# A change to a kernel

A Trainium2 kernel in Tile. Each change is traced through the code before it is run; then its result is given, and at the end why.

## The inputs

From the reference program:

~~~python
D_MODEL = 1024
BATCH = 1
SEQ = 128
DEPTH = 2
DEC_BATCH = 1
DEC_SEQ = 512
PAST_LEN = 128
GRID_W = 64
HEAD_DIM = 64
A_HEADS = 8
A_DK = HEAD_DIM
A_DV = HEAD_DIM
A_W = A_HEADS * A_DV
CONV_K = 5
CHUNK = 64
B_HEADS = 8
B_KV = 2
C_HEADS = 8
C_KV = 2
WINDOW = 128
QBLOCK = 128
D_FF = 4 * D_MODEL
ROPE_THETA = 10000.0
EPS = 1e-6
IN_SIZES = (3 * A_W, A_W, 2 * A_HEADS, 2 * A_HEADS,
            B_HEADS * HEAD_DIM, B_KV * HEAD_DIM, B_KV * HEAD_DIM,
            C_HEADS * HEAD_DIM, C_KV * HEAD_DIM, C_KV * HEAD_DIM, 3 * D_MODEL)
IN_COLS = sum(IN_SIZES)
kernel_name = "hybrid_flow_prefix_gdn_gqa_swa"
~~~

The reference program's inputs, by name, type and shape:

~~~text
x_prompt: float32 [1, 128, 1024]
x_sample: float32 [1, 512, 1024]
cache_k_glob: float32 [1, 2, 128, 2, 64]
cache_v_glob: float32 [1, 2, 128, 2, 64]
cache_k_win: float32 [1, 2, 128, 2, 64]
cache_v_win: float32 [1, 2, 128, 2, 64]
state_delta: float32 [1, 2, 2, 8, 64, 64]
c: float32 [1, 1024]
c_ctx: float32 [1024]
w_mod: float32 [2, 1024, 6144]
b_mod: float32 [2, 6144]
ln1: float32 [2, 1024]
ln2: float32 [2, 1024]
w_in: float32 [2, 1024, 6688]
conv_qkv: float32 [2, 5, 1536]
a_log: float32 [2, 2, 8]
dt_bias: float32 [2, 2, 8]
a_norm: float32 [2, 64]
qk_norm: float32 [2, 4, 64]
sink: float32 [2, 8]
w_br_a: float32 [2, 512, 1024]
w_br_b: float32 [2, 512, 1024]
w_br_c: float32 [2, 512, 1024]
w_o: float32 [2, 1024, 1024]
w_ff1: float32 [2, 1024, 4096]
w_ff2: float32 [2, 4096, 1024]
~~~

## The kernel

This version passes the check below. Parts that the changes do not touch are left out, as marked.

~~~python
from contextlib import ExitStack
import numpy as np
import concourse.bass as bass
import concourse.tile as tile
from concourse import mybir
from concourse._compat import with_exitstack
F32 = mybir.dt.float32
F32R = mybir.dt.float32r
BF16 = mybir.dt.bfloat16
U32 = mybir.dt.uint32
AF = mybir.ActivationFunctionType
ALU = mybir.AluOpType
AX = mybir.AxisListType
P = 128
DM = 1024
NT = 640
NL = 512
HALF = 320
DEPTH = 2
DFF = 4096
KC = 8
EPS = 1e-6
NEG = -1e30
C_ID, C_TRF, C_TRB, C_ONE, C_T64, C_I64, C_SEL, C_QM = 0, 128, 256, 384, 512, 640, 704, 706
C_N = 708
M_GDN, M_BND, M_N = 0, 192, 448
R_ALOG, R_DT, R_QKN, R_SNK = 0, 16, 32, 288
R_N = 296
SLOT = (0, 1, 3, 4, 5)
S_CACHE = 2
A_LN = [2.0 / (2 * i + 1) for i in range(9)]
def bc(ap, axis, n):
    a = ap.unsqueeze(axis)
    shape = list(a.shape)
    shape[axis] = n
    return a.broadcast_to(shape)
@with_exitstack
def kernel_body(ctx: ExitStack, tc: tile.TileContext, d: dict, dbg: dict | None = None):
    nc = tc.nc
    PE, ACT, DVE, POOL = nc.tensor, nc.scalar, nc.vector, nc.gpsimd
    def pool(name, side="left", bufs=1):
        return tc.tile_pool(name=name, bufs=bufs, side=side, reuse_waits="tile")
    cp = ctx.enter_context(tc.tile_pool(name="cp", bufs=1))
    wp = ctx.enter_context(tc.tile_pool(name="wp", bufs=3))
    psum = {}
    def psum_phase(name, **tags):
        if psum:
            psum["stk"].close()
        psum["stk"] = ExitStack()
        psum["pool"] = psum["stk"].enter_context(
            tc.tile_pool(name=name, bufs=1, space=bass.MemoryType.PSUM, reuse_waits="tile"))
        psum["tags"] = tags
    ctx.callback(lambda: psum["stk"].close())
    dp = ctx.enter_context(tc.tile_pool(name="dp", bufs=1, space=bass.MemoryType.DRAM))
    def dump(name, ap):
        if dbg is not None and name in dbg:
            nc.sync.dma_start(out=dbg[name], in_=ap)
    def bank(shape, tag="m", dt=F32):
        return psum["pool"].tile(shape, dt, name=tag, tag=tag, bufs=psum["tags"][tag])
# ... lines 60 to 63 left out
    MUL, ADD, SUB = ALU.mult, ALU.add, ALU.subtract
    cst = cp.tile([P, C_N], F32, name="cst")
# ... lines 66 to 73 left out
    identb = cp.tile([P, P], BF16, name="identb")
    DVE.tensor_copy(identb, ident)
    mraw = wp.tile([P, M_N], F32, name="wraw", tag="wraw", bufs=3)
    nc.sync.dma_start(out=mraw, in_=d["msk"])
    mskb = cp.tile([P, 3, 64], BF16, name="mskb")
    DVE.tensor_copy(mskb, mraw[:, M_GDN:M_GDN + 192].rearrange("p (d i) -> p d i", d=3))
    bandb = cp.tile([P, 2, P], BF16, name="bandb")
    DVE.tensor_copy(bandb, mraw[:, M_BND:M_BND + 256].rearrange("p (d i) -> p d i", d=2))
    ones1 = cp.tile([P, 1], F32, name="ones1")
    DVE.memset(ones1, 1.0)
    mhalf = cp.tile([P, 16], F32, name="mhalf")
    DVE.memset(mhalf, -0.5)
    def low():
        return tc.high_priority(offset=-4000)
    def split(hi, lo, src, lo_eng=None):
        ACT.copy(hi, src)
        (lo_eng or DVE).tensor_tensor(out=lo, in0=src, in1=hi.bitcast(F32), op=SUB)
    def load_w(src, pl, bufs, lo_eng=None):
        n, c = src.shape[1], src.shape[2]
        raw = wp.tile([P, n, c], F32, name="wraw", tag="wraw", bufs=3)
        wh = pl.tile([P, n, c], F32R, name="wh", tag="wh", bufs=bufs)
        wl = pl.tile([P, n, c], F32R, name="wl", tag="wl", bufs=bufs)
        nc.sync.dma_start(out=raw, in_=src)
        split(wh, wl, raw, lo_eng or POOL)
        return wh, wl
    def mm3(ps, wh, wl, xh, xl, first, last):
        PE.matmul(ps, lhsT=wh, rhs=xh, start=first, stop=False)
        PE.matmul(ps, lhsT=wh, rhs=xl, start=False, stop=False)
        PE.matmul(ps, lhsT=wl, rhs=xh, start=False, stop=last)
    def wcols(w, n, a=0, b=P):
        return [w[0][:, k, a:b] for k in range(n)], [w[1][:, k, a:b] for k in range(n)]
    def gemm_fm(w, xh, xl, half, tag="gm"):
        wh, wl = w
        ps = bank([P, HALF], tag)
        s = slice(half * HALF, half * HALF + HALF)
        n = len(wh)
        for k in range(n):
            mm3(ps, wh[k], wl[k], xh[:, k, s], xl[:, k, s], k == 0, k == n - 1)
        return ps
    def powm(out, in_):
        ptt(out=out, in0=in_, in1=mhalf[:, :in_.shape[1]], op=ALU.pow)
    def tanh_half(out, in_):
        ACT.activation(out, in_, AF.Tanh, scale=0.5)
    cc = cp.tile([P, KC, 2], F32, name="cc")
    nc.sync.dma_start(out=cc, in_=d["cc"])
    cth = cp.tile([P, KC, 2], F32, name="cth")
    tanh_half(cth, cc)
    csil = cp.tile([P, KC, 32], F32, name="csil")
# ... lines 122 to 125 left out
    for l in range(DEPTH):
        L = {}
        L["mod"] = cp.tile([P, 48, 2], F32, name=f"mod{l}")
        L["A"] = cp.tile([P, 2, KC, 2], F32, name=f"A{l}")
        L["g1h"] = cp.tile([P, KC, 2], F32, name=f"g1h{l}")
        lay.append(L)
    def mod_unit(l, u):
        L = lay[l]
        ps = bank([P, P], "m")
        for k2 in range(4):
            raw = wp.tile([P, 2, 512], F32, name="wraw", tag="wraw", bufs=3)
# ... lines 137 to 141 left out
        sb = wp.tile([P, P], F32, name="modsb", tag="modsb", bufs=2)
# ... lines 143 to 154 left out
    SEGS = {0: [(0, HALF, 0)], 1: [(HALF, NL, 0), (NL, NT, 1)]}
    GRPS = {0: [(0, 128), (128, 256), (256, 320)], 1: [(320, 384), (384, 512), (512, 640)]}
    def norm(l, n, half, x, hh, hl, npool):
        L = lay[l]
        t0, t1 = half * HALF, half * HALF + HALF
        sh = L["mod"][:, (0 if n == 0 else 24):(8 if n == 0 else 32)]
        acc = npool.tile([P, HALF], F32, name="nacc", tag="nacc", bufs=2)
        for k in range(KC):
            if k == 0:
                ACT.activation(acc, x[:, k, t0:t1], AF.Square)
            else:
                sq = npool.tile([P, HALF], F32, name="nsq", tag="nsq", bufs=2)
# ... lines 167 to 169 left out
        var = npool.tile([P, 3], F32, name="nvar", tag="nvar", bufs=2)
# ... lines 171 to 175 left out
        rstd = npool.tile([P, 3], F32, name="nrstd", tag="nrstd", bufs=2)
# ... lines 177 to 181 left out
        for k in range(KC):
            tmp = npool.tile([P, HALF], F32, name="ntmp", tag="ntmp", bufs=3)
# ... lines 184 to 189 left out
    x_spill = dp.tile([P, KC, NT], F32, name="x_spill")
    a_spill = dp.tile([4, P, NT], F32, name="a_spill")
    t_spill = dp.tile([6, 5, P, 256], F32, name="t_spill")
    g_spill = dp.tile([24, P, NT], F32, name="g_spill")
    hp_ = ctx.enter_context(tc.tile_pool(name="hp", bufs=1, side="right"))
    xpool = ExitStack()
    xp = xpool.enter_context(pool("xp0", "right"))
    x = xp.tile([P, KC, NT], F32, name="x")
# ... lines 198 to 200 left out
    def load_params(l, names):
        shapes = {"b_mod": [P, 48], "ln": [P, 2, KC], "rows": [P, R_N], "conv": [P, 12, 5], "an": [P, 1]}
        for n in names:
            lay[l][n] = cp.tile(shapes[n], F32, name=f"{n}{l}", tag=n, bufs=1 if n == "rows" else 2)
            nc.sync.dma_start(out=lay[l][n], in_=d[n][l])
    psum_phase("ps_in", gm=2, m=4)
    for l in range(DEPTH):
        L = lay[l]
# ... lines 209 to 213 left out
        hh = hp_.tile([P, KC, NT], F32R, name="hh", tag="hh")
        hl = hp_.tile([P, KC, NT], F32R, name="hl", tag="hl")
# ... lines 216 to 225 left out
        def gemm_tm(pieces, t, ps):
            sl = slice(t * P, t * P + P)
            for k in range(KC):
                w = pieces[k // 4]
                PE.matmul(ps, lhsT=hh[:, k, sl], rhs=w[0][:, k % 4], start=(k == 0), stop=False)
                PE.matmul(ps, lhsT=hl[:, k, sl], rhs=w[0][:, k % 4], start=False, stop=False)
                PE.matmul(ps, lhsT=hh[:, k, sl], rhs=w[1][:, k % 4], start=False, stop=(k == KC - 1))
        WB, NG = 3, 8
        GB = dict(cb=2, fraw=2, fgt=2, tm=6, gss=2, grs=2, sv=4, Y=2, wm=5, bb=5, qe=5, op=5)
        psum_phase(f"ps_gd{l}", gm=2, s2=1, m=4)
        gd = ExitStack()
        gp = gd.enter_context(pool(f"gd{l}", "left"))
        def gtile(shape, tag, dt=F32):
            return gp.tile(shape, dt, name=tag, tag=tag, bufs=GB.get(tag, 1))
        def gdn_feat(hp):
            sk = gtile([P, 3, 642], "sk")
            for i in range(3):
                cb = gtile([P, 646], "cb")
                for a, b in ((0, 2), (514, 516), (644, 646)):
                    POOL.memset(cb[:, a:b], 0.0)
                w = wcols(load_w(d["w_fm"][l, hp * 3 + i], gp, WB), KC)
                for half in range(2):
                    ps = gemm_fm(w, hh, hl, half)
                    if half == 0:
                        ACT.copy(cb[:, 2:322], ps)
                    else:
                        ACT.copy(cb[:, 322:514], ps[:, 0:192])
                        ACT.copy(cb[:, 516:644], ps[:, 192:320])
                acc = sk[:, i]
                ci = (4 + hp, hp, 8 + hp)[i]
                ACT.mul(acc, cb[:, 0:642], L["conv"][:, ci, 0:1])
                for j in range(1, 5):
                    stt(out=acc, in0=cb[:, j:j + 642], scalar=L["conv"][:, ci, j:j + 1], in1=acc, op0=MUL, op1=ADD)
                th = gtile([P, 642], "so")
                tanh_half(th, acc)
                stt(out=acc, in0=th, scalar=1.0, in1=acc, op0=ADD, op1=MUL)
            return sk
        def tm_unit(blk):
            pieces = [load_w(d["w_tm"][l, blk, i], gp, WB) for i in range(2)]
            for t in range(5):
                ps = bank([P, 256], "gm")
                with low():
                    gemm_tm(pieces, t, ps)
                raw = gtile([P, 256], "fraw")
                ACT.copy(raw, ps)
                nc.sync.dma_start(out=t_spill[blk, t], in_=raw)
        def gate_unit(j):
            w = wcols(load_w(d["w_fm"][l, 16 + j], gp, WB), KC)
            gt = gtile([P, NT], "fgt")
            for half in range(2):
                s = slice(half * HALF, half * HALF + HALF)
                with low():
                    ps = gemm_fm(w, hh, hl, half)
                tanh_half(gt[:, s], ps)
            nc.sync.dma_start(out=g_spill[j], in_=gt)
# ... lines 281 to 283 left out
        if l == 0:
            mods = [(0.5, mod_unit, (i // 12, i % 12)) for i in range(4, 24)]
            step = len(units) / len(mods)
            for i, u in enumerate(mods):
                units.insert(i + int((i + 1) * step), u)
        total = sum(u[0] for u in units)
        credit = [0.0]
        def fill(share):
            credit[0] += share * total
            while units and credit[0] >= units[0][0] - 1e-6:
                n, f, a = units.pop(0)
                credit[0] -= n
                f(*a)
        sk0 = gdn_feat(0)
        ba = gtile([P, 5, 32], "ba")
        wba = load_w(d["w_ba"][l], gp, WB)
        for t in range(5):
            ps = bank([P, 32], "gm")
            sl = slice(t * P, t * P + P)
            for k in range(KC):
                PE.matmul(ps, lhsT=hh[:, k, sl], rhs=wba[0][:, k], start=(k == 0), stop=False)
                PE.matmul(ps, lhsT=hl[:, k, sl], rhs=wba[0][:, k], start=False, stop=False)
                PE.matmul(ps, lhsT=hh[:, k, sl], rhs=wba[1][:, k], start=False, stop=(k == KC - 1))
            ACT.copy(ba[:, t], ps)
        X = gtile([P, 2, 2, 5, 8], "ee")
        bar = ba.rearrange("p t (a d h) -> p a d t h", a=2, d=2)
        ts(out=X[:, 0], in0=bar[:, 0], scalar1=-1.0, scalar2=None, op0=MUL)
        dtr = row[:, R_DT:R_DT + 16].rearrange("p (d h) -> p d h", d=2)
        tt(out=X[:, 1], in0=bar[:, 1], in1=bc(dtr, 2, 5), op=ADD)
        Xf = X.rearrange("p a d t h -> p (a d t h)")
        sa, su, sz, s2 = (gtile([P, 160], n) for n in ("kgb", "qeg", "kq", "gi"))
        sp = gtile([P, 2, 2, 5, 8], "rm")
        spf = sp.rearrange("p a d t h -> p (a d t h)")
        ACT.activation(sa, Xf, AF.Abs)
        ACT.activation(su, sa, AF.Exp, scale=-1.0)
        ts(out=sa, in0=su, scalar1=2.0, scalar2=None, op0=ADD)
        DVE.reciprocal(out=sa, in_=sa)
        tt(out=sz, in0=su, in1=sa, op=MUL)
        tt(out=s2, in0=sz, in1=sz, op=MUL)
        ts(out=sa, in0=s2, scalar1=A_LN[8], scalar2=None, op0=MUL)
        for i in range(7, 0, -1):
            stt(out=sa, in0=sa, scalar=A_LN[i], in1=s2, op0=ADD, op1=MUL)
# ... lines 326 to 329 left out
        lnb = gtile([P, 2, 5, 8], "lnb")
        ts(out=lnb, in0=sp[:, 0], scalar1=-1.0, scalar2=None, op0=MUL)
        g = gtile([P, 2, 5, 8], "g")
        for dd in range(2):
# ... lines 334 to 337 left out
        for dd in range(2):
            gr = g[:, dd].rearrange("p t h -> p (t h)")
            PE.matmul(pgc[:, 0, dd], lhsT=tri[dd], rhs=gr, start=True, stop=True)
            PE.matmul(pgc[:, 1, dd], lhsT=onesc, rhs=gr, start=True, stop=True)
            for c in range(2):
                PE.matmul(gs[64 * dd:64 * dd + 64, c], lhsT=onesc[:, 64 * c:64 * c + 64], rhs=gr,
                          start=True, stop=True)
        gc = gtile([P, 2, 5, 8], "gc")
        DVE.tensor_copy(gc.rearrange("p d t h -> p d (t h)"), pgc[:, 0])
        c3 = gtile([P, 3, 5, 8], "c3")
        tt(out=c3[:, 0:2], in0=gc, in1=lnb, op=SUB)
        ts(out=c3[:, 2], in0=gc[:, 1], scalar1=-1.0, scalar2=None, op0=MUL)
        kbe = gtile([P, 2, 5, 8], "kbe")
        tt(out=kbe.rearrange("p d t h -> p d (t h)"), in0=pgc[:, 1],
# ... lines 352 to 358 left out
        for i in range(2):
            stt(out=neg[:, i], in0=nd, scalar=qmask[:, i:i + 1], in1=eg[:, 1], op0=MUL, op1=ADD)
        ts(out=neg, in0=neg, scalar1=-1.0, scalar2=None, op0=MUL)
        egs = gtile([P, 2, 5, 8], "egs")
        ACT.activation(egs.rearrange("p c t h -> p c (t h)"), gs, AF.Exp)
        stA = gtile([P, 8, 64], "stA")
        nc.sync.dma_start(out=stA, in_=d["state"][l])
        cnt = [0, 0]
        def gdn_prep(hp, t, sk, stg):
            off = t * P if t < 4 else 514
            h2 = slice(2 * hp, 2 * hp + 2)
            ptm = bank([P, 3, P], "m")
            for i in range(3):
                PE.transpose(ptm[:, i], sk[:, i, off:off + P], ident)
            tm = gtile([P, 3, 2, 64], "tm")
            sq = gtile([P, 4, 64], "gsq")
            kq4 = ptm[:, 0:2].rearrange("p a (h e) -> p (a h) e", h=2)
            ACT.activation(sq, kq4, AF.Square)
            ss = gtile([P, 4], "gss")
            DVE.tensor_reduce(out=ss, in_=sq, axis=AX.X, op=ADD)
            POOL.tensor_scalar(out=ss[:, 0:2], in0=ss[:, 0:2], scalar1=4 * EPS, scalar2=1.0, op0=ADD, op1=MUL)
            POOL.tensor_scalar(out=ss[:, 2:4], in0=ss[:, 2:4], scalar1=4 * EPS, scalar2=64.0, op0=ADD, op1=MUL)
            rs = gtile([P, 4], "grs")
            powm(rs, ss)
            tt(out=tm[:, 1:3].rearrange("p a h e -> p (a h) e"), in0=kq4, in1=bc(rs, 2, 64), op=MUL)
            ACT.mul(tm[:, 0].rearrange("p h e -> p (h e)"), ptm[:, 2], 0.5)
            pkq = bank([P, 2, P], "m")
            for i in range(2):
                PE.transpose(pkq[:, i], tm[:, 1 + i].rearrange("p h e -> p (h e)"), ident)
            kq = gtile([P, 2, P], "kq")
            ACT.copy(kq, pkq)
            rm = gtile([P, 3, 2, 64], "rm")
            lb = gtile([P, 2, 64], "rlb")
            ptt(out=rm[:, 0:2], in0=bc(g[:, :, t, h2], 3, 64), in1=bc(t64, 2, 2), op=MUL)
            ptt(out=lb, in0=bc(lnb[:, 1, t, h2], 2, 64), in1=bc(i64, 1, 2), op=MUL)
            ptt(out=rm[:, 2], in0=lb, in1=rm[:, 1], op=SUB)
            pgr = bank([P, 3, 2, 64], "m")
            PE.matmul(pgr, lhsT=onesc, rhs=rm, start=True, stop=False)
            PE.matmul(pgr, lhsT=identb, rhs=bc(mskb, 2, 2), start=False, stop=True)
            ee = gtile([P, 3, 2, 64], "ee")
            tt(out=ee, in0=pgr, in1=bc(c3[:, :, t, h2], 3, 64), op=SUB)
            ACT.activation(ee, ee, AF.Exp)
            pk = bank([P, 2, 512], "s2")
            for h in range(2):
                for c in range(2):
                    PE.matmul(pk[64 * c:64 * c + 64, h, 0:128], lhsT=kq[64 * h:64 * h + 64, 0, 64 * c:64 * c + 64],
                              rhs=kq[64 * h:64 * h + 64, :, 64 * c:64 * c + 64], start=True, stop=True)
            LB, AB = lbd[cnt[0] % NLB], abd[cnt[0] % NLB]
            cnt[0] += 1
            for q in range(4):
                s = slice(32 * q, 32 * q + 32)
                a, b = 32 * (q % 2), 32 * (1 - q % 2)
                so = slice(32 * (q ^ 1), 32 * (q ^ 1) + 32)
                tt(out=stg[s, 4 * t:4 * t + 4].rearrange("p (k h) i -> p k h i", k=2),
                   in0=bc(pk[s, :, a:a + 32], 1, 2), in1=ee[s, 0:3:2, :, a:a + 32], op=MUL)
                tt(out=LB[s, :, so], in0=pk[s, :, b:b + 32], in1=ee[s, q % 2, :, b:b + 32], op=MUL)
            for c in range(2):
                s = slice(64 * c, 64 * c + 64)
                tt(out=AB[s, :, s].rearrange("p (d h) i -> p d h i", d=2), in0=bc(pk[s, :, 64:128], 1, 2),
                   in1=ee[s, 0:2], op=MUL)
            return dict(tm=tm, LB=LB, AB=AB)
        def gdn_solve(stg):
            W = gtile([P, 32, 32], "sv")
            XX = gtile([P, 32, 32], "sv")
            tmp = gtile([P, 256], "stmp")
            DVE.transpose(out=W.rearrange("p i j -> p (i j)"), in_=stg.rearrange("p u i -> p i u"))
            POOL.memset(XX, 0.0)
            POOL.memset(XX.rearrange("p a b -> p (a b)")[:, 0:1024:33], 1.0)
            for s in range(31):
                n, m = 31 - s, s + 1
                tv = tmp[:, 0:n * m].rearrange("p (a b) -> p a b", a=n)
                tt(out=tv, in0=bc(W[:, s + 1:32, s], 2, m), in1=bc(XX[:, s, 0:m], 1, n), op=MUL)
                tt(out=XX[:, s + 1:32, 0:m], in0=XX[:, s + 1:32, 0:m], in1=tv, op=SUB)
            da = gtile([P, 32, 32], "sv")
            db = gtile([P, 32, 32], "sv")
            DVE.transpose(out=da.rearrange("p u r -> p r u"), in_=XX.rearrange("p r c -> p (r c)"))
            DVE.transpose(out=db.rearrange("p u c -> p c u"), in_=XX.rearrange("p r c -> p c r"))
            return da, db
        def gdn_post(hp, t, pr, da, db):
            i = cnt[1] % NBD
            cnt[1] += 1
            D1, D2 = dbd[2 * i], dbd[2 * i + 1]
            tm, LB, AB = pr["tm"], pr["LB"], pr["AB"]
            h2 = slice(2 * hp, 2 * hp + 2)
            for q in range(4):
                s = slice(32 * q, 32 * q + 32)
                fa, fb = da[s, 4 * t:4 * t + 2], db[s, 4 * t + 2:4 * t + 4]
                POOL.tensor_copy(D1[s, :, s], fb if q % 2 else fa)
                ACT.copy(D2[s, :, s], fa if q % 2 else fb)
            kgb = gtile([P, 2, 2, 64], "kgb")
            qeg = gtile([P, 2, 2, 64], "qeg")
            ptt(out=kgb, in0=bc(tm[:, 1], 1, 2), in1=bc(kbe[:, :, t, h2], 3, 64), op=MUL)
            ptt(out=qeg.rearrange("p h d e -> p d h e"), in0=bc(tm[:, 2], 1, 2), in1=bc(eg[:, :, t, h2], 3, 64), op=MUL)
            tt(out=tm[:, 2], in0=tm[:, 1], in1=bc(neg[:, 0, t, h2], 2, 64), op=MUL)
            tt(out=tm[:, 1], in0=tm[:, 1], in1=bc(neg[:, 1, t, h2], 2, 64), op=MUL)
            Y = gtile([P, 4, P], "Y")
            pz = bank([P, 2, P], "m")
            for h in range(2):
                PE.matmul(pz[:, h], lhsT=D1[:, h], rhs=tm[:, 0:3:2, h], start=True, stop=True)
            ACT.copy(Y.rearrange("p (d h) e -> p d (h e)", d=2), bc(pz.rearrange("p h e -> p (h e)"), 1, 2))
            pv = bank([P, 2, 2, 64], "m")
            for h in range(2):
                PE.matmul(pv[:, h], lhsT=LB[:, h], rhs=Y[:, h], start=True, stop=True)
            r2 = gtile([P, 2, 2, 64], "r2")
            tt(out=r2, in0=tm[:, 0:2].rearrange("p s h e -> p h s e"), in1=pv, op=SUB)
            py = bank([P, 2, P], "m")
            for h in range(2):
                PE.matmul(py[:, h], lhsT=D2[:, h], rhs=r2[:, h].rearrange("p s e -> p (s e)"), start=True, stop=True)
            for dd in range(2):
                DVE.copy_predicated(Y[:, 2 * dd:2 * dd + 2].rearrange("p h e -> p (h e)"),
                                    qmask[:, 1 - dd:2 - dd].bitcast(U32).broadcast_to([P, 256]),
                                    py.rearrange("p h e -> p (h e)"))
            def yv(u):
                return Y[:, u, 0:64]
            def yw(u):
                return Y[:, u, 64:128]
            wm = gtile([P, 2, 2, 64], "wm")
            bb = gtile([P, 2, 2, 64], "bb")
            gi = gtile([P, 2, 2, 64], "gi")
            ptt(out=gi, in0=bc(egs[:, :, t, h2], 3, 64), in1=bc(bc(i64, 1, 2), 1, 2), op=MUL)
            for c in range(2):
                s = slice(64 * c, 64 * c + 64)
                pwb = bank([P, 2, 2, 64], "m")
                for h in range(2):
                    for dd in range(2):
                        u = dd * 2 + h
                        o = slice(64 * dd, 64 * dd + 64)
                        PE.matmul(pwb[o, 0, h], lhsT=yw(u)[s], rhs=kgb[s, dd, h], start=True, stop=True)
                    for dd in range(2):
                        u = dd * 2 + h
                        o = slice(64 * dd, 64 * dd + 64)
                        PE.matmul(pwb[o, 1, h], lhsT=kgb[s, dd, h], rhs=yv(u)[s], start=True, stop=True)
                tt(out=wm[:, c], in0=pwb[:, 0], in1=gi[:, c], op=ADD)
                ACT.copy(bb[:, c], pwb[:, 1])
            pq = bank([P, 2, P], "m")
            for h in range(2):
                PE.matmul(pq[:, h], lhsT=qeg[:, h].rearrange("p d e -> p (d e)"), rhs=ident, is_transpose=True,
                          start=True, stop=False, skip_group_check=True)
                for dd in range(2):
                    u = dd * 2 + h
                    PE.matmul(pq[64 * dd:64 * dd + 64, h], lhsT=yw(u), rhs=AB[:, u], start=False, stop=True,
                              skip_group_check=True)
            qe = gtile([P, 2, P], "qe")
            ACT.copy(qe, pq)
            po = bank([P, P], "m")
            for dd in range(2):
                for h in range(2):
                    u = dd * 2 + h
                    PE.matmul(po[64 * h:64 * h + 64], lhsT=yv(u), rhs=AB[:, u], start=(dd == 0), stop=(dd == 1))
            op_ = gtile([P, P], "op")
            ACT.copy(op_, po)
            return dict(wm=wm, bb=bb, qe=qe, op=op_)
        def gdn_scan(hp, post, oh):
            H = gtile([P, 10, 2, 64], "H")
            Hf = gtile([P, 2, 64], "Hf")
            h2 = slice(2 * hp, 2 * hp + 2)
            POOL.tensor_copy(H[0:64, 0], stA[0:64, h2])
            POOL.tensor_copy(H[64:128, 7], stA[64:128, h2])
            POOL.memset(H[0:64, 8], 0.0)
            POOL.memset(H[64:128, 9], 0.0)
            def step(cf, cb_, of, ob):
                ps = bank([P, 2, 64], "m")
                for h in range(2):
                    for dd, c in ((0, cf), (1, cb_)):
                        s = slice(64 * dd, 64 * dd + 64)
                        PE.matmul(ps[s, h], lhsT=post[c // 2]["wm"][s, c % 2, h], rhs=H[s, c, h],
                                  start=True, stop=True)
                for dd, c, o in ((0, cf, of), (1, cb_, ob)):
                    s = slice(64 * dd, 64 * dd + 64)
                    tt(out=o[s], in0=ps[s], in1=post[c // 2]["bb"][s, c % 2], op=ADD)
            for n in range(7):
                step(n, 7 - n, H[:, n + 1], H[:, 6 - n])
            step(8, 9, H[:, 9], H[:, 8])
            step(9, 8, Hf, Hf)
            nc.sync.dma_start(out=d["o_state"][l, :, h2], in_=Hf)
            for t in range(5):
                ps = bank([P, P], "m")
                for c in range(2):
                    for h in range(2):
                        PE.matmul(ps[64 * h:64 * h + 64, 64 * c:64 * c + 64], lhsT=H[:, 2 * t + c, h],
                                  rhs=post[t]["qe"][:, h, 64 * c:64 * c + 64], start=True, stop=True)
                tt(out=oh[:, t * P:t * P + P], in0=ps, in1=post[t]["op"], op=ADD)
        def gdn_out(hp, oh):
            w = wcols(load_w(d["w_fm"][l, 12 + hp], gp, WB), KC)
            zz = gtile([P, NT], "zz")
            for half in range(2):
                s = slice(half * HALF, half * HALF + HALF)
                ps = gemm_fm(w, hh, hl, half)
                zt = gtile([P, HALF], "zh")
                tanh_half(zt, ps)
                stt(out=zz[:, s], in0=zt, scalar=1.0, in1=ps, op0=ADD, op1=MUL)
            so = gtile([P, NT], "so")
            ACT.activation(so, oh, AF.Square)
            pst = bank([P, 5, 2], "m")
            for t in range(5):
                for c in range(2):
                    PE.matmul(pst[64 * c:64 * c + 64, t], lhsT=so[:, t * P + 64 * c:t * P + 64 * c + 64], rhs=sel2,
                              start=True, stop=True)
            vr = gtile([P, 10], "vr")
            ts(out=vr, in0=pst.rearrange("p t h -> p (t h)"), scalar1=4.0 / 64, scalar2=4 * EPS, op0=MUL, op1=ADD)
            rv = gtile([P, 5, 2], "rv")
            powm(rv.rearrange("p t h -> p (t h)"), vr)
            stt(out=zz, in0=oh, scalar=L["an"][:, 0:1], in1=zz, op0=MUL, op1=MUL)
            pb = bank([P, 4, P], "m")
            pb2 = bank([P, P], "m")
            for t in range(5):
                for h in range(2):
                    o = slice(64 * h, 64 * h + 64)
                    PE.matmul(pb[o, t] if t < 4 else pb2[o], lhsT=rv[:, t, h:h + 1].broadcast_to([P, 64]), rhs=ident,
                              start=True, stop=True)
            tt(out=zz[:, 0:NL], in0=zz[:, 0:NL], in1=pb.rearrange("p t i -> p (t i)"), op=MUL)
            tt(out=zz[:, NL:NT], in0=zz[:, NL:NT], in1=pb2, op=MUL)
            nc.sync.dma_start(out=a_spill[hp], in_=zz)
        NBD, NLB = 2, 5
        lbd = [gtile([P, 2, P], f"lbd{i}") for i in range(NLB)]
        dbd = [gtile([P, 2, P], f"dbd{i}") for i in range(2 * NBD)]
        abd = [gtile([P, 4, P], f"abd{i}") for i in range(NLB)]
        for z in lbd + dbd + abd:
            POOL.memset(z, 0.0)
        def new_stg():
            stg = gtile([P, 32, 32], "sv")
            POOL.memset(stg[:, 20:32], 0.0)
            return stg
        stg = new_stg()
        prep = []
        for t in range(5):
            prep.append(gdn_prep(0, t, sk0, stg))
            fill(0.03)
        dab = gdn_solve(stg)
        for hp in range(4):
            if hp < 3:
                sk, stg = gdn_feat(hp + 1), new_stg()
            nprep, post = [], []
            for t in range(5):
                post.append(gdn_post(hp, t, prep[t], *dab))
                fill(0.03)
                if hp < 3:
                    nprep.append(gdn_prep(hp + 1, t, sk, stg))
            if hp < 3:
                ndab = gdn_solve(stg)
            oh = gtile([P, NT], "oh")
            gdn_scan(hp, post, oh)
            fill(0.03)
            gdn_out(hp, oh)
            fill(0.03)
            prep, dab = nprep, ndab
        fill(1.0)
        gd.close()
        ystk = ExitStack()
        yp = ystk.enter_context(pool(f"yp{l}", "right"))
        ya = yp.tile([P, 4, NT], F32, name="ya", tag="ya")
# ... lines 610 to 615 left out
        def atile(shape, tag, bufs=1, dt=F32):
            return ap.tile(shape, dt, name=tag, tag=tag, bufs=bufs)
# ... lines 618 to 637 left out
        def k_store(kf, slot, KT):
            st = atile([P, 2, 2, 2, 64], "kst", 1, F32R)
            ACT.copy(st[:, :, 0], bc(kf, 2, 2))
            tt(out=st[:, :, 1], in0=bc(kf, 2, 2), in1=st[:, :, 0].bitcast(F32), op=SUB)
            pt = bank([P, 4, P], "m")
            sv = st.bitcast(F32).rearrange("p k a r e -> p (k a) (r e)")
            for i in range(4):
                PE.transpose(pt[:, i], sv[:, i], ident)
            ACT.copy(KT[:, :, :, slot * P:slot * P + P], pt.rearrange("p (k a) j -> p k a j", k=2))
        def v_store(vf, slot, VT):
            ACT.copy(VT[:, slot, :, 64:128], vf)
            tt(out=VT[:, slot, :, 0:64], in0=vf, in1=VT[:, slot, :, 64:128].bitcast(F32), op=SUB)
# ... lines 650 to 652 left out
        def attention(m, yt):
            qn = row[:, R_QKN:R_QKN + 256].rearrange("p (n e) -> p n e", n=4)
            tabs = []
            for i in range(2):
                TA = atile([P, 4, 64], f"TA{i}")
                TB = atile([P, 4, 64], f"TB{i}")
# ... lines 659 to 667 left out
            KT = atile([P, 2, 2, 768], "KT", 1, F32R)
            VT = atile([P, 6, 2, P], "VT", 1, F32R)
# ... lines 670 to 686 left out
            for kv in range(2):
                QT = atile([P, 5, 4, P], "QT", 1, F32R)
# ... lines 689 to 768 left out
        yh = bp.tile([P, 4, NT], F32R, name="yh", tag="yh")
        yl = bp.tile([P, 4, NT], F32R, name="yl", tag="yl")
        mg = bp.tile([P, KC, NT], F32, name="mg", tag="mg")
        def ysplit(yt):
            for c in range(4):
                split(yh[:, c], yl[:, c], yt[:, c])
        def branch(bi, first):
            for j2 in range(4):
                wb = load_w(d["w_br"][l, bi, j2], ap, 2)
                for jj in range(2):
                    j = j2 * 2 + jj
                    jg = bi * 8 + j
                    if jg < NG:
                        gts = bp.tile([P, NT], F32, name="gts", tag="gts", bufs=3)
# ... lines 783 to 786 left out
                    for half in range(2):
# ... lines 788 to 790 left out
                        else:
                            pg = gemm_fm(wg, hh, hl, half)
                            gt = bp.tile([P, HALF], F32, name="gt", tag="gt", bufs=2)
# ... lines 794 to 800 left out
        yb = bp.tile([P, 4, NT], F32, name="yb", tag="yb")
        ysplit(ya)
        attention(0, yb)
        yc = yp.tile([P, 4, NT], F32, name="yc", tag="ya")
# ... lines 805 to 813 left out
        mh = hp_.tile([P, KC, NT], F32R, name="mh", tag="hh")
        ml = hp_.tile([P, KC, NT], F32R, name="ml", tag="hl")
# ... lines 816 to 823 left out
        x = xp.tile([P, KC, NT], F32, name="x")
        for j in range(KC):
            nc.sync.dma_start(out=x[:, j], in_=d["xT"][:, j] if l == 0 else x_spill[:, j])
        def resid(j, half, ps, gate):
            t0 = half * HALF
            for a, b, c in SEGS[half]:
                stt(out=x[:, j, a:b], in0=ps[:, a - t0:b - t0], scalar=gate[:, j, c:c + 1], in1=x[:, j, a:b],
                    op0=MUL, op1=ADD)
# ... lines 832 to 838 left out
        h2h = hp_.tile([P, KC, NT], F32R, name="h2h", tag="hh")
        h2l = hp_.tile([P, KC, NT], F32R, name="h2l", tag="hl")
# ... lines 841 to 844 left out
        with pool(f"ff{l}", "left") as fp:
            def ff1(gi_):
                rh = fp.tile([P, 4, NT], F32R, name="rh", tag="rh", bufs=2)
                rl = fp.tile([P, 4, NT], F32R, name="rl", tag="rl", bufs=2)
                for c in range(4):
                    w = wcols(load_w(d["w_ff1"][l, gi_ * 4 + c], fp, 5, DVE), KC)
                    for half in range(2):
                        s = slice(half * HALF, half * HALF + HALF)
                        ps = gemm_fm(w, h2h, h2l, half)
                        r = fp.tile([P, HALF], F32, name="fr", tag="fr", bufs=2)
                        ACT.activation(r, ps, AF.Relu)
                        r2 = fp.tile([P, HALF], F32, name="fr2", tag="fr2", bufs=2)
# ... lines 857 to 917 left out
def _pack(w):
# ... lines 919 to 928 left out
    rows = np.concatenate([w["a_log"].reshape(DEPTH, 16), w["dt_bias"].reshape(DEPTH, 16),
                           w["qk_norm"].reshape(DEPTH, 256), w["sink"]], 1)
# ... lines 931 to 937 left out
    def fm(cols):
        return cols.reshape(DEPTH, KC, P, -1, P).transpose(0, 3, 2, 1, 4)
    q, k, v = fm(wi[:, :, 0:512]), fm(wi[:, :, 512:1024]), fm(wi[:, :, 1024:1536])
    qkv = np.stack([k, q, v], 2).reshape(DEPTH, 12, P, KC, P)
    o["w_fm"] = a(np.concatenate([qkv, fm(wi[:, :, 1536:2048]), fm(wi[:, :, 3616:6688])], 1))
    def tm(cols):
        n = cols.shape[-1]
        return cols.reshape(DEPTH, 2, 4, P, n).transpose(0, 1, 3, 2, 4)
# ... lines 946 to 949 left out
    def kc(x, g, kk, c):
        return x.reshape(DEPTH, g, kk, P, -1, c).transpose(0, 1, 4, 3, 2, 5)
# ... lines 952 to 956 left out
_OUTS = {"yT": (P, KC, NT), "o_kg": (DEPTH, P, 2, 64), "o_vg": (DEPTH, P, 2, 64), "o_kw": (DEPTH, P, 2, 64),
         "o_vw": (DEPTH, P, 2, 64), "o_state": (DEPTH, P, 8, 64)}
def kernel(**inputs):
# ... lines 960 to 965 left out
    d = {n: nc.dram_tensor(n, a.shape, _mybir.dt.from_np(a.dtype), kind="ExternalInput").ap()
         for n, a in arrays.items()}
    for n, s in _OUTS.items():
        d[n] = nc.dram_tensor(n, s, F32, kind="ExternalOutput").ap()
# ... lines 970 to 977 left out
~~~

## The check

Each version is built for the chip and then run in the instruction-level simulator with its race detector on. The run must end, and the outputs must be finite and agree with the reference within bounds. A version can fail by a data race, a semaphore race, a deadlock, NaN or inf, wrong values, a read of memory that it has not written, or a refusal by the build. The simulator fills memory that was never written with NaN and refuses most reads of bytes that still belong to an earlier tile. Tile gives a tile its slot at its first write; tiles of one tag take their slots in the order in which the code first writes them, while other ready work may be reordered; a deadlock over slots is found when the kernel is built.

## Change 1, to the kernel above

~~~diff
--- before.py
+++ after.py
@@ -34,6 +34,31 @@
     shape = list(a.shape)
     shape[axis] = n
     return a.broadcast_to(shape)
+def seq(*gens):
+    for g in gens:
+        yield from g
+def pipe(gens, depth):
+    gens, active = list(gens), []
+    while gens or active:
+        while gens and len(active) < depth:
+            active.append(gens.pop(0))
+        for g in list(active):
+            try:
+                next(g)
+            except StopIteration:
+                active.remove(g)
+        yield
+def weave(*gens):
+    active = list(gens)
+    while active:
+        live = False
+        for g in list(active):
+            try:
+                live |= next(g) is None
+            except StopIteration:
+                active.remove(g)
+        if not live:
+            return
 @with_exitstack
 def kernel_body(ctx: ExitStack, tc: tile.TileContext, d: dict, dbg: dict | None = None):
     nc = tc.nc
@@ -231,14 +256,14 @@
                 PE.matmul(ps, lhsT=hl[:, k, sl], rhs=w[0][:, k % 4], start=False, stop=False)
                 PE.matmul(ps, lhsT=hh[:, k, sl], rhs=w[1][:, k % 4], start=False, stop=(k == KC - 1))
         WB, NG = 3, 8
-        GB = dict(cb=2, fraw=2, fgt=2, tm=6, gss=2, grs=2, sv=4, Y=2, wm=5, bb=5, qe=5, op=5)
+        PD, QD, NBD, NLB = 2, 2, 2, 6
+        GB = dict(cb=2, fraw=2, fgt=2, tm=NLB, gss=2, grs=2, sv=4, Y=2, wm=5, bb=5, qe=5, op=5)
         psum_phase(f"ps_gd{l}", gm=2, s2=1, m=4)
         gd = ExitStack()
         gp = gd.enter_context(pool(f"gd{l}", "left"))
         def gtile(shape, tag, dt=F32):
             return gp.tile(shape, dt, name=tag, tag=tag, bufs=GB.get(tag, 1))
-        def gdn_feat(hp):
-            sk = gtile([P, 3, 642], "sk")
+        def gdn_feat(hp, sk):
             for i in range(3):
                 cb = gtile([P, 646], "cb")
                 for a, b in ((0, 2), (514, 516), (644, 646)):
@@ -251,15 +276,17 @@
                     else:
                         ACT.copy(cb[:, 322:514], ps[:, 0:192])
                         ACT.copy(cb[:, 516:644], ps[:, 192:320])
+                yield
                 acc = sk[:, i]
                 ci = (4 + hp, hp, 8 + hp)[i]
                 ACT.mul(acc, cb[:, 0:642], L["conv"][:, ci, 0:1])
                 for j in range(1, 5):
                     stt(out=acc, in0=cb[:, j:j + 642], scalar=L["conv"][:, ci, j:j + 1], in1=acc, op0=MUL, op1=ADD)
+                yield
                 th = gtile([P, 642], "so")
                 tanh_half(th, acc)
                 stt(out=acc, in0=th, scalar=1.0, in1=acc, op0=ADD, op1=MUL)
-            return sk
+                yield
         def tm_unit(blk):
             pieces = [load_w(d["w_tm"][l, blk, i], gp, WB) for i in range(2)]
             for t in range(5):
@@ -288,13 +315,18 @@
                 units.insert(i + int((i + 1) * step), u)
         total = sum(u[0] for u in units)
         credit = [0.0]
+        def filler(share):
+            while True:
+                fill(share)
+                yield True
         def fill(share):
             credit[0] += share * total
             while units and credit[0] >= units[0][0] - 1e-6:
                 n, f, a = units.pop(0)
                 credit[0] -= n
                 f(*a)
-        sk0 = gdn_feat(0)
+        sk = gtile([P, 3, 642], "sk")
+        weave(gdn_feat(0, sk))
         ba = gtile([P, 5, 32], "ba")
         wba = load_w(d["w_ba"][l], gp, WB)
         for t in range(5):
@@ -363,8 +395,13 @@
         ACT.activation(egs.rearrange("p c t h -> p c (t h)"), gs, AF.Exp)
         stA = gtile([P, 8, 64], "stA")
         nc.sync.dma_start(out=stA, in_=d["state"][l])
-        cnt = [0, 0]
-        def gdn_prep(hp, t, sk, stg):
+        cnt, busy, dbusy = [0, 0], {}, {}
+        def gdn_prep(hp, t, sk, stg, out):
+            ix = cnt[0] % NLB
+            cnt[0] += 1
+            while busy.get(ix):
+                yield
+            busy[ix] = True
             off = t * P if t < 4 else 514
             h2 = slice(2 * hp, 2 * hp + 2)
             ptm = bank([P, 3, P], "m")
@@ -378,13 +415,16 @@
             DVE.tensor_reduce(out=ss, in_=sq, axis=AX.X, op=ADD)
             POOL.tensor_scalar(out=ss[:, 0:2], in0=ss[:, 0:2], scalar1=4 * EPS, scalar2=1.0, op0=ADD, op1=MUL)
             POOL.tensor_scalar(out=ss[:, 2:4], in0=ss[:, 2:4], scalar1=4 * EPS, scalar2=64.0, op0=ADD, op1=MUL)
+            yield
             rs = gtile([P, 4], "grs")
             powm(rs, ss)
             tt(out=tm[:, 1:3].rearrange("p a h e -> p (a h) e"), in0=kq4, in1=bc(rs, 2, 64), op=MUL)
             ACT.mul(tm[:, 0].rearrange("p h e -> p (h e)"), ptm[:, 2], 0.5)
+            yield
             pkq = bank([P, 2, P], "m")
             for i in range(2):
                 PE.transpose(pkq[:, i], tm[:, 1 + i].rearrange("p h e -> p (h e)"), ident)
+            yield
             kq = gtile([P, 2, P], "kq")
             ACT.copy(kq, pkq)
             rm = gtile([P, 3, 2, 64], "rm")
@@ -392,19 +432,22 @@
             ptt(out=rm[:, 0:2], in0=bc(g[:, :, t, h2], 3, 64), in1=bc(t64, 2, 2), op=MUL)
             ptt(out=lb, in0=bc(lnb[:, 1, t, h2], 2, 64), in1=bc(i64, 1, 2), op=MUL)
             ptt(out=rm[:, 2], in0=lb, in1=rm[:, 1], op=SUB)
+            yield
             pgr = bank([P, 3, 2, 64], "m")
             PE.matmul(pgr, lhsT=onesc, rhs=rm, start=True, stop=False)
             PE.matmul(pgr, lhsT=identb, rhs=bc(mskb, 2, 2), start=False, stop=True)
+            yield
             ee = gtile([P, 3, 2, 64], "ee")
             tt(out=ee, in0=pgr, in1=bc(c3[:, :, t, h2], 3, 64), op=SUB)
             ACT.activation(ee, ee, AF.Exp)
+            yield
             pk = bank([P, 2, 512], "s2")
             for h in range(2):
                 for c in range(2):
                     PE.matmul(pk[64 * c:64 * c + 64, h, 0:128], lhsT=kq[64 * h:64 * h + 64, 0, 64 * c:64 * c + 64],
                               rhs=kq[64 * h:64 * h + 64, :, 64 * c:64 * c + 64], start=True, stop=True)
-            LB, AB = lbd[cnt[0] % NLB], abd[cnt[0] % NLB]
-            cnt[0] += 1
+            yield
+            LB, AB = lbd[ix], abd[ix]
             for q in range(4):
                 s = slice(32 * q, 32 * q + 32)
                 a, b = 32 * (q % 2), 32 * (1 - q % 2)
@@ -412,12 +455,13 @@
                 tt(out=stg[s, 4 * t:4 * t + 4].rearrange("p (k h) i -> p k h i", k=2),
                    in0=bc(pk[s, :, a:a + 32], 1, 2), in1=ee[s, 0:3:2, :, a:a + 32], op=MUL)
                 tt(out=LB[s, :, so], in0=pk[s, :, b:b + 32], in1=ee[s, q % 2, :, b:b + 32], op=MUL)
+            yield
             for c in range(2):
                 s = slice(64 * c, 64 * c + 64)
                 tt(out=AB[s, :, s].rearrange("p (d h) i -> p d h i", d=2), in0=bc(pk[s, :, 64:128], 1, 2),
                    in1=ee[s, 0:2], op=MUL)
-            return dict(tm=tm, LB=LB, AB=AB)
-        def gdn_solve(stg):
+            out[t] = dict(tm=tm, LB=LB, AB=AB, ix=ix)
+        def gdn_solve(stg, out):
             W = gtile([P, 32, 32], "sv")
             XX = gtile([P, 32, 32], "sv")
             tmp = gtile([P, 256], "stmp")
@@ -429,14 +473,20 @@
                 tv = tmp[:, 0:n * m].rearrange("p (a b) -> p a b", a=n)
                 tt(out=tv, in0=bc(W[:, s + 1:32, s], 2, m), in1=bc(XX[:, s, 0:m], 1, n), op=MUL)
                 tt(out=XX[:, s + 1:32, 0:m], in0=XX[:, s + 1:32, 0:m], in1=tv, op=SUB)
+                if s % 3 == 2:
+                    yield
             da = gtile([P, 32, 32], "sv")
             db = gtile([P, 32, 32], "sv")
             DVE.transpose(out=da.rearrange("p u r -> p r u"), in_=XX.rearrange("p r c -> p (r c)"))
             DVE.transpose(out=db.rearrange("p u c -> p c u"), in_=XX.rearrange("p r c -> p c r"))
-            return da, db
-        def gdn_post(hp, t, pr, da, db):
+            out[:] = [da, db]
+            yield
+        def gdn_post(hp, t, pr, da, db, res):
             i = cnt[1] % NBD
             cnt[1] += 1
+            while dbusy.get(i):
+                yield
+            dbusy[i] = True
             D1, D2 = dbd[2 * i], dbd[2 * i + 1]
             tm, LB, AB = pr["tm"], pr["LB"], pr["AB"]
             h2 = slice(2 * hp, 2 * hp + 2)
@@ -451,19 +501,25 @@
             ptt(out=qeg.rearrange("p h d e -> p d h e"), in0=bc(tm[:, 2], 1, 2), in1=bc(eg[:, :, t, h2], 3, 64), op=MUL)
             tt(out=tm[:, 2], in0=tm[:, 1], in1=bc(neg[:, 0, t, h2], 2, 64), op=MUL)
             tt(out=tm[:, 1], in0=tm[:, 1], in1=bc(neg[:, 1, t, h2], 2, 64), op=MUL)
+            yield
             Y = gtile([P, 4, P], "Y")
             pz = bank([P, 2, P], "m")
             for h in range(2):
                 PE.matmul(pz[:, h], lhsT=D1[:, h], rhs=tm[:, 0:3:2, h], start=True, stop=True)
+            yield
             ACT.copy(Y.rearrange("p (d h) e -> p d (h e)", d=2), bc(pz.rearrange("p h e -> p (h e)"), 1, 2))
+            yield
             pv = bank([P, 2, 2, 64], "m")
             for h in range(2):
                 PE.matmul(pv[:, h], lhsT=LB[:, h], rhs=Y[:, h], start=True, stop=True)
+            yield
             r2 = gtile([P, 2, 2, 64], "r2")
             tt(out=r2, in0=tm[:, 0:2].rearrange("p s h e -> p h s e"), in1=pv, op=SUB)
+            yield
             py = bank([P, 2, P], "m")
             for h in range(2):
                 PE.matmul(py[:, h], lhsT=D2[:, h], rhs=r2[:, h].rearrange("p s e -> p (s e)"), start=True, stop=True)
+            yield
             for dd in range(2):
                 DVE.copy_predicated(Y[:, 2 * dd:2 * dd + 2].rearrange("p h e -> p (h e)"),
                                     qmask[:, 1 - dd:2 - dd].bitcast(U32).broadcast_to([P, 256]),
@@ -472,6 +528,7 @@
                 return Y[:, u, 0:64]
             def yw(u):
                 return Y[:, u, 64:128]
+            yield
             wm = gtile([P, 2, 2, 64], "wm")
             bb = gtile([P, 2, 2, 64], "bb")
             gi = gtile([P, 2, 2, 64], "gi")
@@ -490,6 +547,8 @@
                         PE.matmul(pwb[o, 1, h], lhsT=kgb[s, dd, h], rhs=yv(u)[s], start=True, stop=True)
                 tt(out=wm[:, c], in0=pwb[:, 0], in1=gi[:, c], op=ADD)
                 ACT.copy(bb[:, c], pwb[:, 1])
+                yield
+            yield
             pq = bank([P, 2, P], "m")
             for h in range(2):
                 PE.matmul(pq[:, h], lhsT=qeg[:, h].rearrange("p d e -> p (d e)"), rhs=ident, is_transpose=True,
@@ -498,16 +557,20 @@
                     u = dd * 2 + h
                     PE.matmul(pq[64 * dd:64 * dd + 64, h], lhsT=yw(u), rhs=AB[:, u], start=False, stop=True,
                               skip_group_check=True)
+            yield
             qe = gtile([P, 2, P], "qe")
             ACT.copy(qe, pq)
+            yield
             po = bank([P, P], "m")
             for dd in range(2):
                 for h in range(2):
                     u = dd * 2 + h
                     PE.matmul(po[64 * h:64 * h + 64], lhsT=yv(u), rhs=AB[:, u], start=(dd == 0), stop=(dd == 1))
+            yield
             op_ = gtile([P, P], "op")
             ACT.copy(op_, po)
-            return dict(wm=wm, bb=bb, qe=qe, op=op_)
+            busy[pr["ix"]] = dbusy[i] = False
+            res[t] = dict(wm=wm, bb=bb, qe=qe, op=op_)
         def gdn_scan(hp, post, oh):
             H = gtile([P, 10, 2, 64], "H")
             Hf = gtile([P, 2, 64], "Hf")
@@ -528,8 +591,10 @@
                     tt(out=o[s], in0=ps[s], in1=post[c // 2]["bb"][s, c % 2], op=ADD)
             for n in range(7):
                 step(n, 7 - n, H[:, n + 1], H[:, 6 - n])
+                yield
             step(8, 9, H[:, 9], H[:, 8])
             step(9, 8, Hf, Hf)
+            yield
             nc.sync.dma_start(out=d["o_state"][l, :, h2], in_=Hf)
             for t in range(5):
                 ps = bank([P, P], "m")
@@ -538,15 +603,19 @@
                         PE.matmul(ps[64 * h:64 * h + 64, 64 * c:64 * c + 64], lhsT=H[:, 2 * t + c, h],
                                   rhs=post[t]["qe"][:, h, 64 * c:64 * c + 64], start=True, stop=True)
                 tt(out=oh[:, t * P:t * P + P], in0=ps, in1=post[t]["op"], op=ADD)
+                if t % 2:
+                    yield
         def gdn_out(hp, oh):
             w = wcols(load_w(d["w_fm"][l, 12 + hp], gp, WB), KC)
             zz = gtile([P, NT], "zz")
             for half in range(2):
                 s = slice(half * HALF, half * HALF + HALF)
                 ps = gemm_fm(w, hh, hl, half)
+                yield
                 zt = gtile([P, HALF], "zh")
                 tanh_half(zt, ps)
                 stt(out=zz[:, s], in0=zt, scalar=1.0, in1=ps, op0=ADD, op1=MUL)
+            yield
             so = gtile([P, NT], "so")
             ACT.activation(so, oh, AF.Square)
             pst = bank([P, 5, 2], "m")
@@ -554,11 +623,14 @@
                 for c in range(2):
                     PE.matmul(pst[64 * c:64 * c + 64, t], lhsT=so[:, t * P + 64 * c:t * P + 64 * c + 64], rhs=sel2,
                               start=True, stop=True)
+            yield
             vr = gtile([P, 10], "vr")
             ts(out=vr, in0=pst.rearrange("p t h -> p (t h)"), scalar1=4.0 / 64, scalar2=4 * EPS, op0=MUL, op1=ADD)
+            yield
             rv = gtile([P, 5, 2], "rv")
             powm(rv.rearrange("p t h -> p (t h)"), vr)
             stt(out=zz, in0=oh, scalar=L["an"][:, 0:1], in1=zz, op0=MUL, op1=MUL)
+            yield
             pb = bank([P, 4, P], "m")
             pb2 = bank([P, P], "m")
             for t in range(5):
@@ -566,10 +638,10 @@
                     o = slice(64 * h, 64 * h + 64)
                     PE.matmul(pb[o, t] if t < 4 else pb2[o], lhsT=rv[:, t, h:h + 1].broadcast_to([P, 64]), rhs=ident,
                               start=True, stop=True)
+            yield
             tt(out=zz[:, 0:NL], in0=zz[:, 0:NL], in1=pb.rearrange("p t i -> p (t i)"), op=MUL)
             tt(out=zz[:, NL:NT], in0=zz[:, NL:NT], in1=pb2, op=MUL)
             nc.sync.dma_start(out=a_spill[hp], in_=zz)
-        NBD, NLB = 2, 5
         lbd = [gtile([P, 2, P], f"lbd{i}") for i in range(NLB)]
         dbd = [gtile([P, 2, P], f"dbd{i}") for i in range(2 * NBD)]
         abd = [gtile([P, 4, P], f"abd{i}") for i in range(NLB)]
@@ -579,28 +651,20 @@
             stg = gtile([P, 32, 32], "sv")
             POOL.memset(stg[:, 20:32], 0.0)
             return stg
-        stg = new_stg()
-        prep = []
-        for t in range(5):
-            prep.append(gdn_prep(0, t, sk0, stg))
-            fill(0.03)
-        dab = gdn_solve(stg)
+        stg, prep, dab = new_stg(), {}, []
+        weave(seq(pipe([gdn_prep(0, t, sk, stg, prep) for t in range(5)], PD), gdn_solve(stg, dab)), filler(0.008))
         for hp in range(4):
+            post, nprep, ndab = {}, {}, []
+            oh = gtile([P, NT], "oh")
+            a_chain = seq(pipe([gdn_post(hp, t, prep[t], *dab, post) for t in range(5)], QD), gdn_scan(hp, post, oh),
+                          gdn_out(hp, oh))
+            b_chain = seq()
             if hp < 3:
-                sk, stg = gdn_feat(hp + 1), new_stg()
-            nprep, post = [], []
-            for t in range(5):
-                post.append(gdn_post(hp, t, prep[t], *dab))
-                fill(0.03)
-                if hp < 3:
-                    nprep.append(gdn_prep(hp + 1, t, sk, stg))
-            if hp < 3:
-                ndab = gdn_solve(stg)
-            oh = gtile([P, NT], "oh")
-            gdn_scan(hp, post, oh)
-            fill(0.03)
-            gdn_out(hp, oh)
-            fill(0.03)
+                sk, stg = gtile([P, 3, 642], "sk"), new_stg()
+                b_chain = seq(gdn_feat(hp + 1, sk),
+                              pipe([gdn_prep(hp + 1, t, sk, stg, nprep) for t in range(5)], PD),
+                              gdn_solve(stg, ndab))
+            weave(a_chain, b_chain, filler(0.005))
             prep, dab = nprep, ndab
         fill(1.0)
         gd.close()
~~~

### Trace

1. The diff, in order.
- Helpers `seq`, `pipe`, `weave`: they build and drive Python generators and set emission order only.
- `GB`: `tm=NLB` (5 live per head pair, now 6 slots); `NLB` 5 to 6, so one more `lbd` (1024 B) and `abd` (2048 B) per partition; `PD, QD, NBD = 2, 2, 2`.
- `gdn_feat`: takes `sk`, yields three times per `i`; tags `cb`, `so`, `wh`/`wl`, bank `gm`.
- `filler`: calls `fill` each round and yields True.
- `gdn_prep`: index `ix` guarded by `busy`, eight yields; tags `tm`, `gsq`, `kq`, `rm`, `rlb`, `ee`, banks `m` and `s2`.
- `gdn_solve`: ten yields in the loop and one at the end; tag `sv` (4 slots).
- `gdn_post`: `dbusy` guard, thirteen yields; tags `kgb`, `qeg`, `Y`, `r2`, `wm`, `bb`, `gi`, `qe`, `op`, bank `m`.
- `gdn_scan`, `gdn_out`: yields; tags `H`, `Hf`, `zz`, `zh`, `so`.
- Driver: pairs of preps and posts are interleaved, next to the following head pair's features, preps and solve.

2. Does `weave` finish, and finish everything? `live |= next(g) is None` counts plain yields; the filler's True does not count. A round with no plain yield means both chains have ended. `prep[t]` and `*dab` in the list comprehension are evaluated after the previous `weave`, so both are filled by then.

3. Can the `busy` guard spin for ever? The first preps take `ix` 0 to 4. For `hp = 0` the next preps take 5, 0, 1, 2, 3. A post needs 14 calls: t0 and t1 run in rounds 1 to 14, t2 and t3 in 15 to 28, t4 in 29 to 42. Features take rounds 1 to 9. Prep t0 (`ix` 5) runs in 10 to 18; t1 waits on `ix` 0, cleared in round 14. t3 needs `ix` 2, cleared in round 28, as is `ix` 3 for t4. Next, `hp = 1` takes 4, 5, 0, 1, 2, and slot 4 was freed by post t4. No Python spin arises. The same guard keeps at most six `tm`, `lbd` and `abd` in use.

4. `sv` has four slots: do stg0, W0, XX0, da0, db0, stg1, W1, XX1 fit in emission order? db0 takes stg0's place, stg1 W0's, W1 XX0's, and XX1 da0's. da0 and db0 are last read at the start of post t4, round 29. By step 3 the last preps end at round 36, so the solve begins at round 37. XX1's first write is therefore emitted after every reader of da0, and no later-emitted reader blocks it.

5. Interleaved preps share one-slot tags. `rm` t1 waits for `pgr` t0, which is before `pgr` t1 in the `m` order. `kq` t1 waits for `pk` t0, which needs only `kq` t0 and an `s2` bank. Meanwhile pkq t1 may stay in its bank, but ptm t0 and ptm t1 have left theirs for the two `pgr`. `ee` t1 waits for the `AB` writes of t0, whose operands come from t0 alone. Each wait points to work that does not need t1.

6. Interleaved posts, same question. `Y` has 2 slots and `wm`, `bb`, `qe`, `op` have 5. `kgb`, `qeg`, `r2` and `gi` are not in `GB`, so `GB.get(tag, 1)` gives each one slot. `pipe(..., QD)` runs t0 and t1 in lockstep:
- round 1: `ptt(out=kgb, ...)` for t0, then for t1;
- rounds 2, 4, 6: `pz`, `pv`, `py` for t0, then t1;
- round 8: `pwb` with c=0 for t0, then c=0 for t1;
- round 9: `pwb` with c=1 for t0, then c=1 for t1.
The split of round 8 from round 9 is the added `yield` after `ACT.copy(bb[:, c], pwb[:, 1])`.

7. What frees `kgb` of t0? Its readers are `PE.matmul(pwb[o, 0, h], lhsT=yw(u)[s], rhs=kgb[s, dd, h], ...)` and the matmul into `pwb[o, 1, h]`, for both c. Partitions 64 to 127 are read only with c=1. Hence t1's `kgb` has no slot until the c=1 matmuls of t0 are done.

8. Can those c=1 matmuls go early, since PE work may be reordered? Their output is a new tile of tag `m`. First writes within one tag keep code order, and that order is: pwb(t0,c0), pwb(t1,c0), pwb(t0,c1), pwb(t1,c1). So pwb(t0,c1) cannot be first written before pwb(t1,c0). The first write of pwb(t1,c0) is a matmul whose `rhs` is t1's `kgb`.

9. The circle: kgb(t1) needs the slot of kgb(t0); that needs the matmuls of pwb(t0,c1); that tile must come after pwb(t1,c0); and that reads kgb(t1). Do the four `m` banks open it? The block is the order of first writes, not a lack of banks, so a free bank does not help. Could `kgb` t1 be written in t0's place anyway? A slot is released only after all accessors, so no. Before the change a post ran to its end before the next began, and both c tiles of t0 preceded every tile of t1.

10. The other one-slot tags in the post. `r2` t1 waits for `py` t0, which precedes `py` t1: no circle. `gi` t1 waits for `wm[:, 1]` of t0 and only delays a reader of pwb(t1,c0), which holds one of four banks. `qeg` t1 waits for `pq` t0, and `pq` t0 precedes `pq` t1. Only `kgb` is read by two `m` tiles of one post with the other post's tile between.

11. `gdn_out` keeps `w` over one yield with three `wh` slots. A filler step that loads two weight tiles still fits; a step that needs three at once would make a similar circle over `gm`. The unit list is left out, so this stays open. `so` is written and read within one step in both of its users. The three larger buffer groups add 1536 + 1024 + 2048 = 4608 B per partition; the total cannot be formed from the printed lines.

12. Weighing: the `kgb` circle is met by the first pair of posts at `hp = 0` in layer 0, and rests on one slot, the lockstep of two posts, and the `m` order, on any schedule. Space and the `wh` case remain unproved. The forecast is a deadlock over slots, found when the kernel is built.

Verdict before the run: it deadlocks (chance of passing: 4 in 100).

### Result

The version deadlocked.

~~~text
DeadlockException: Deadlock detected!
Tile rows1_17647 (needed by I-17648, InstDMACopy from kernel.py::230) is waiting for a slot of tag 'rows' of pool 'cp' (bufs=1); all of that tag's slots are held by rows0_111.
Tile H_5057 (needed by I-5059, InstTensorCopy from kernel.py::578) is waiting for a slot of tag 'H' (without tag= or offset=, a tile's tag is its name) of pool 'gd0' (bufs=1); all of that tag's slots are held by H_3209.
Tile gi_2206 (needed by I-2207, InstTensorTensor from kernel.py::535) is waiting for a slot of tag 'gi' (without tag= or offset=, a tile's tag is its name) of pool 'gd0' (bufs=1); all of that tag's slots are held by gi_2191.
Tile kgb_1948 (needed by I-1950, InstTensorTensor from kernel.py::500) is waiting for a slot of tag 'kgb' (without tag= or offset=, a tile's tag is its name) of pool 'gd0' (bufs=1); all of that tag's slots are held by kgb_1934.
Tile qeg_1949 (needed by I-1951, InstTensorTensor from kernel.py::501) is waiting for a slot of tag 'qeg' (without tag= or offset=, a tile's tag is its name) of pool 'gd0' (bufs=1); all of that tag's slots are held by qeg_1935.
Tile rm_2628 (needed by I-2630, InstTensorTensor from kernel.py::432) is waiting for a slot of tag 'rm' (without tag= or offset=, a tile's tag is its name) of pool 'gd0' (bufs=1); all of that tag's slots are held by rm_2496.
Tile rlb_2727 (needed by I-2729, InstTensorTensor from kernel.py::433) is waiting for a slot of tag 'rlb' (without tag= or offset=, a tile's tag is its name) of pool 'gd0' (bufs=1); all of that tag's slots are held by rlb_2629.
Tile wraw_2461 (needed by I-2462, InstDMACopy from kernel.py::162) is waiting for a slot of tag 'wraw' (without tag= or offset=, a tile's tag is its name) of pool 'wp' (bufs=3); all of that tag's slots are held by wraw_2431, wraw_2441, wraw_2451.
[cut]
~~~

## Trying a fix

Steps 6 to 9 found this fault. The message's `kgb_1948` waits for the single slot held by `kgb_1934`; `qeg_1949` and `gi_2206` wait likewise behind it. The repair can put both `pwb` tiles of one post before the next post's; removing the inner `yield` does so without space.

~~~diff
--- before.py
+++ after.py
@@ -548,5 +548,4 @@
                 tt(out=wm[:, c], in0=pwb[:, 0], in1=gi[:, c], op=ADD)
                 ACT.copy(bb[:, c], pwb[:, 1])
-                yield
             yield
             pq = bank([P, 2, P], "m")
~~~

The order becomes pwb(t0,c0), pwb(t0,c1), pwb(t1,c0), pwb(t1,c1), so the readers of the first `kgb` need nothing of t1. A post now takes 12 calls; guards clear in rounds 12, 24 and 36, and the solve still starts after post t4 has read `da`. No buffer grows. Open risks are the left-out units and a space total close to the limit. Passing is likelier than not. Chance of passing: 77 in 100.

The patched version deadlocked.

~~~text
DeadlockException: Deadlock detected!
Tile rows1_17647 (needed by I-17648, InstDMACopy from kernel.py::230) is waiting for a slot of tag 'rows' of pool 'cp' (bufs=1); all of that tag's slots are held by rows0_111.
Tile H_4849 (needed by I-4851, InstTensorCopy from kernel.py::577) is waiting for a slot of tag 'H' (without tag= or offset=, a tile's tag is its name) of pool 'gd0' (bufs=1); all of that tag's slots are held by H_3167.
Tile gi_2217 (needed by I-2218, InstTensorTensor from kernel.py::535) is waiting for a slot of tag 'gi' (without tag= or offset=, a tile's tag is its name) of pool 'gd0' (bufs=1); all of that tag's slots are held by gi_2191.
Tile kgb_1948 (needed by I-1950, InstTensorTensor from kernel.py::500) is waiting for a slot of tag 'kgb' (without tag= or offset=, a tile's tag is its name) of pool 'gd0' (bufs=1); all of that tag's slots are held by kgb_1934.
[cut]
~~~

### A second try, on top of the first

The run shows that the first cause was too narrow: with both `pwb` tiles of a post together, `kgb_1948` still waits for `kgb_1934`. The circle closes earlier. In `gdn_post`, `ptt(out=kgb, ...)` and `ptt(out=qeg..., ...)` read `tm[:, 1]` and `tm[:, 2]`, which the next two `tt` lines overwrite, and `pz` reads the new `tm[:, 2]`. So `pz` of t1 waits for `kgb` and `qeg` of t1. In tag `m` that `pz` precedes `pwb` and `pq` of t0, whose matmuls free the one `kgb` and the one `qeg`. The `yield` after `ACT.copy(bb[:, c], pwb[:, 1])` was not the only closure and returns. Two posts in flight need two slots of each tag. `gi_2217` waits only behind this; the message is cut.

~~~diff
--- before.py
+++ after.py
@@ -258,5 +258,5 @@
         WB, NG = 3, 8
         PD, QD, NBD, NLB = 2, 2, 2, 6
-        GB = dict(cb=2, fraw=2, fgt=2, tm=NLB, gss=2, grs=2, sv=4, Y=2, wm=5, bb=5, qe=5, op=5)
+        GB = dict(cb=2, fraw=2, fgt=1, tm=NLB, gss=2, grs=2, sv=4, Y=2, wm=5, bb=5, qe=5, op=5, kgb=QD, qeg=QD)
         psum_phase(f"ps_gd{l}", gm=2, s2=1, m=4)
         gd = ExitStack()
@@ -548,4 +548,5 @@
                 tt(out=wm[:, c], in0=pwb[:, 0], in1=gi[:, c], op=ADD)
                 ACT.copy(bb[:, c], pwb[:, 1])
+                yield
             yield
             pq = bank([P, 2, P], "m")
~~~

Both posts can write `kgb` and `qeg` at once, so `pz` of t1 waits for nothing of t0 that comes later in tag `m`. `r2` and `gi` keep one slot: their holders need only `py` and `pwb` of t0, with banks left. The new slots add 2048 B per partition; `fgt=1` gives back 2560 B, as the total is close to the limit, and only makes a gate unit wait for its predecessor's DMA. The left-out units remain a risk. Chance of passing: 80 in 100.

The patched version passed the check.

The pass shows that this patch removes the deadlock; it was not run on a chip. It cures the fault and keeps the change's interleaving. `fgt=1` gives up the overlap of two gate units, adds order outside the circle, and rests on a guess, since "the total is close to the limit" depends on left-out lines. No run tested `kgb=QD`, `qeg=QD` or `fgt=1` alone. "So `pz` of t1 waits for `kgb`" overstates: by bytes it needs `qeg`.

## Why change 1 failed

The repeated C=0, C=1 order of `pwb` was one closure, not the whole cause. Two earlier ones remain without it. `pz` of t1 reads the new `tm[:, 2]`, which can be written only after t1's `qeg` has read the old one. `r2` of t1 reads the new `tm[:, 1]`, which can be written only after t1's `kgb` has read the old one, and `py` reads `r2`.

In code order of tag `m`, `pz` and `py` of t1 both come before `pwb` and `pq` of t0. Those last tiles hold the matmuls that release t0's `kgb` and `qeg`. With one slot each, `kgb` and `qeg` therefore make two circles in their own right.

The deciding rule is the check's: tiles of one tag are first written in code order. Before the change each post ended before the next began. A second slot for both tags opens the circles.

On a chip. The build stops while the instructions are being ordered, so no program exists and nothing reaches a chip.

The trace in hindsight. The forecast of a deadlock was right, but the account was too narrow. Steps 6 and 8 hold: the posts run in lockstep, and tag `m` keeps code order. Step 10 is false where it finds that `qeg` makes no circle: it looked at `pq` of t1 and passed over `pz` of t1, which waits for the overwritten `tm[:, 2]`.

Step 11 is false in "1536 + 1024 + 2048 = 4608 B": the base already had `tm=6`, so the growth of these groups is 1024 + 2048 = 3072 B.

Step 11's `wh` doubt rested on the left-out unit list. The patched version keeps `WB` 3 and the same `gdn_out` and passes, so no such circle stopped it. The patched version takes 512 B less per partition in these groups than the failing version.

To carry over. When a unit is split by yields and two units run interleaved, list every tag with fewer slots than units in flight whose tile is still used after a yield. Then check whether any of its readers writes, or waits for, a tile of a shared tag that comes, in code order, after a tile of the other unit which needs that same slot. Follow the need through overwrites too: a tile may have to be written because its writer reads old bytes that must be read before they are replaced.
